# A change to a kernel

A Trainium2 kernel in Tile for eight cores. Each change is traced through the code before it is run; then its result is given, and at the end why.

## The inputs

From the reference program:

~~~python
D_MODEL = 2048
BATCH = 1
SEQ = 1024
DEPTH = 1
PLE_DIM = 256
D_MIX = D_MODEL
D_GLA = D_MIX // 2
D_SB = D_MIX - D_GLA
GLA_HEADS = 4
GLA_DK = (D_GLA // 2) // GLA_HEADS
GLA_DV = D_GLA // GLA_HEADS
GLA_GATE_RANK = 16
GLA_TAU = 16.0
GLA_CHUNK = 64
SB_HEADS = 8
SB_DH = D_SB // SB_HEADS
SB_BLOCK = 128
EPS = 1e-6
GLA_QK = GLA_HEADS * GLA_DK
SPLITS = [GLA_QK, GLA_QK, D_GLA, D_GLA, GLA_GATE_RANK, D_SB, D_SB, D_SB, D_SB]
D_IN = sum(SPLITS)
kernel_name = "hybrid_gla_stickbreaking_parallel_heads"
_drawn_inputs = setup_float32
def setup_float32(seed: int = 0) -> dict:
    key = jax.random.key(0)
    ks = jax.random.split(key, 12)
    f32 = jnp.float32
    x = jax.random.normal(ks[0], (BATCH, SEQ, D_MODEL), f32)
    p = jax.random.normal(ks[1], (DEPTH, BATCH, SEQ, PLE_DIM), f32)
    g_pre = 1.0 + 0.02 * jax.random.normal(ks[2], (DEPTH, D_MODEL), f32)
    w_in = jax.random.normal(ks[3], (DEPTH, D_MODEL, D_IN), f32) * D_MODEL ** -0.5
    w_a2 = jax.random.normal(ks[4], (DEPTH, GLA_GATE_RANK, GLA_QK), f32) * GLA_GATE_RANK ** -0.5
    b_a = 0.1 * jax.random.normal(ks[5], (DEPTH, GLA_QK), f32)
    g_gla_head = 1.0 + 0.02 * jax.random.normal(ks[6], (DEPTH, GLA_DV), f32)
    w_out = jax.random.normal(ks[7], (DEPTH, D_MIX, D_MODEL), f32) * D_MIX ** -0.5
    g_post = 1.0 + 0.02 * jax.random.normal(ks[8], (DEPTH, D_MODEL), f32)
    w_ple_gate = jax.random.normal(ks[9], (DEPTH, D_MODEL, D_MODEL), f32) * D_MODEL ** -0.5
    b_ple_gate = 0.02 * jax.random.normal(ks[10], (DEPTH, D_MODEL), f32)
    w_ple_proj = jax.random.normal(ks[11], (DEPTH, PLE_DIM, D_MODEL), f32) * PLE_DIM ** -0.5
    return {"x": x, "p": p, "g_pre": g_pre, "w_in": w_in, "w_a2": w_a2, "b_a": b_a,
            "g_gla_head": g_gla_head, "w_out": w_out, "g_post": g_post,
            "w_ple_gate": w_ple_gate, "b_ple_gate": b_ple_gate, "w_ple_proj": w_ple_proj}
def setup_float32(seed=0):
    import zlib
    import numpy as np
    out = dict(_drawn_inputs(seed))
    spreads = {}
    factors = {}
    for name, (base, spread) in spreads.items():
        noise = np.random.default_rng([zlib.crc32(name.encode()), seed]).standard_normal(out[name].shape)
        drawn = base * np.exp(spread * noise) if base else spread * noise
        out[name] = __import__('jax').numpy.asarray(drawn.astype(out[name].dtype))
    for name, factor in factors.items():
        out[name] = (out[name] * factor).astype(out[name].dtype)
    return out
def setup_inputs():
    return {k: jnp.asarray(v).astype(jnp.bfloat16) for k, v in setup_float32(0).items()}
~~~

## The kernel

This version passes the check below.

~~~python
import concourse.bass as bass
from concourse import mybir
from concourse.kernels.custom_comms.mesh import (
    tile_mesh_allgather_device,
    tile_mesh_alltoall_device,
)
from contextlib import ExitStack
F32 = mybir.dt.float32
BF = mybir.dt.bfloat16
ACT = mybir.ActivationFunctionType
OP = mybir.AluOpType
GROUPS = [list(range(8))]
P = 128
EPS = 1e-6
KB = 1024
CL = 1e17
def input_shard_spec():
    return {
        "p": (None, None, ("core_a", "core_b", "hbm"), None),
        "w_a2": (None, None, ("core_a", "core_b")),
        "b_a": (None, ("core_a", "core_b")),
        "g_gla_head": (None, "hbm"),
    }
def kernel(tc, ins, outs):
    with ExitStack() as es:
        build(tc, ins, outs, es)
class Filler:
    def __init__(self):
        self.q = []
    def add(self, g):
        self.q.append(g)
    def run(self, n):
        while n > 0 and self.q:
            try:
                next(self.q[0])
                n -= 1
            except StopIteration:
                self.q.pop(0)
    def drain(self):
        self.run(10 ** 9)
    def drain_first(self, k):
        left = len(self.q) - k
        while len(self.q) > max(left, 0):
            try:
                next(self.q[0])
            except StopIteration:
                self.q.pop(0)
def build(tc, ins, outs, es):
    nc = tc.nc
    x, p_in, w_in = ins["x"], ins["p"], ins["w_in"]
    out = outs[0]
    pid = nc.sync.partition_id()
    head = pid // 2
    const = es.enter_context(tc.tile_pool(name="const", bufs=1))
    big = es.enter_context(tc.tile_pool(name="big", bufs=1))
    att = es.enter_context(tc.tile_pool(name="att", bufs=1))
    work = es.enter_context(tc.tile_pool(name="work", bufs=2))
    mmp = es.enter_context(tc.tile_pool(name="mm", bufs=4, space=bass.MemoryType.PSUM))
    zzp = es.enter_context(tc.tile_pool(name="zz", bufs=2, space=bass.MemoryType.PSUM))
    trp = es.enter_context(tc.tile_pool(name="tr", bufs=1, space=bass.MemoryType.PSUM))
    pop = es.enter_context(tc.tile_pool(name="po", bufs=1, space=bass.MemoryType.PSUM))
    def mm(w=512, name="mm"):
        return mmp.tile([P, w], F32, name=name, tag="mm")
    wr = w_in[0].rearrange("(k p) c -> p k c", p=P)
    def wload(dst, off):
        nc.sync.dma_start(out=dst, in_=wr[:, :, bass.ds(off, dst.shape[-1])])
    xt = [big.tile([P, 2048], BF, name=f"x{i}", tag="x", bufs=3, offset=65 * KB) for i in range(8)]
    def xload(i):
        nc.sync.dma_start(out=xt[i][:], in_=x[0, i * P:(i + 1) * P, :])
    wA = big.tile([P, 16, 128], BF, name="wA", offset=52 * KB)
    wB = big.tile([P, 16, 144], BF, name="wB", offset=56 * KB)
    wC = big.tile([P, 16, 128], BF, name="wC", offset=61 * KB)
    wqk = big.tile([P, 16, 256], BF, name="wqk", offset=44 * KB)
    wsg = big.tile([P, 16, 128], BF, name="wsg", offset=40 * KB)
    wgqk = big.tile([P, 16, 256], BF, name="wgqk", offset=32 * KB)
    xT = big.tile([P, 16, 1024], BF, name="xT", offset=0)
    gprow = const.tile([16, P], BF, name="gprow")
    xload(0)
    nc.scalar.dma_start(out=gprow[:], in_=ins["g_pre"][0].rearrange("(k p) -> k p", p=P))
    wload(wA[:], pid * P + 5136)
    xload(1)
    xload(2)
    wload(wB[:, :, 0:128], pid * P + 1024)
    nc.sync.dma_start(out=wB[:, :, 128:144], in_=wr[:, :, 3072:3088])
    xload(3)
    wload(wqk[:, :, 0:128], pid * P + 3088)
    wload(wqk[:, :, 128:256], pid * P + 4112)
    for i in range(4, 8):
        xload(i)
    wa2 = const.tile([16, P], BF, name="wa2")
    nc.scalar.dma_start(out=wa2[:], in_=ins["w_a2"][0])
    ba = const.tile([P, 1], BF, name="ba")
    nc.scalar.dma_start(out=ba[:], in_=ins["b_a"][0].rearrange("(p o) -> p o", o=1))
    wload(wgqk[:, :, 0:128], head * P)
    wload(wgqk[:, :, 128:256], head * P + 512)
    wload(wsg[:], pid * P + 6160)
    wload(wC[:], pid * P + 2048)
    ghead = const.tile([P, P], BF, name="ghead")
    nc.sync.dma_start(out=ghead[:], in_=ins["g_gla_head"][0:1, :].broadcast_to([P, P]))
    wov = ins["w_out"][0].rearrange("(k p) c -> p k c", p=P)
    wos = [big.tile([P, 2048], BF, name=f"wos{k}", offset=(77 + 4 * k) * KB) for k in range(8)]
    for k in range(8):
        nc.sync.dma_start(out=wos[k][:], in_=wov[:, 8 + k, :])
    pin = const.tile([P, 256], BF, name="pin")
    nc.sync.dma_start(out=pin[:], in_=p_in[0, 0])
    wple = big.tile([P, 2, 2048], BF, name="wple", offset=65 * KB)
    nc.sync.dma_start(out=wple[:], in_=ins["w_ple_proj"][0].rearrange("(k p) c -> p k c", p=P))
    ident = const.tile([P, P], BF, name="ident")
    ones_pp = const.tile([P, P], BF, name="ones_pp")
    nc.gpsimd.memset(ones_pp[:], 1.0)
    zreg = nc.gpsimd.to_reg(0.0)
    nc.gpsimd.affine_select(ident[:], ones_pp[:], [[-1, P]], OP.is_equal, zreg, base=0, channel_multiplier=1)
    mhalf = const.tile([P, 4], F32, name="mhalf")
    nc.gpsimd.memset(mhalf[:], -0.5)
    identf = const.tile([P, P], F32, name="identf")
    nc.gpsimd.tensor_copy(identf[:], ident[:])
    onesf = const.tile([P, P], F32, name="onesf")
    nc.gpsimd.memset(onesf[:], 1.0)
    pen0 = work.tile([P, P], BF, name="pen0", bufs=1)
    nc.gpsimd.memset(pen0[:], -1e30)
    pen = const.tile([P, P], BF, name="pen")
    nc.gpsimd.affine_select(pen[:], pen0[:], [[1, P]], OP.is_ge, zreg, base=0, channel_multiplier=-1)
    keep = const.tile([P, P], BF, name="keep")
    nc.gpsimd.affine_select(keep[:], ones_pp[:], [[1, P]], OP.is_ge, zreg, base=0, channel_multiplier=-1)
    zeros = const.tile([P, 1], BF, name="zeros")
    nc.gpsimd.memset(zeros[:], 0.0)
    cmask = const.tile([P, 8, P], BF, name="cmask")
    nc.gpsimd.memset(cmask[:], 1.0)
    nc.gpsimd.memset(cmask[:, :, 0:1], 0.0)
    S = att.tile([P, 8, P], BF, name="S")
    nc.gpsimd.memset(S[:], 0.0)
    vsb = att.tile([P, 8, P], BF, name="vsb")
    vg = att.tile([P, 8, P], BF, name="vg")
    gateg = att.tile([P, 8, P], BF, name="gateg")
    lrT = att.tile([16, 1024], BF, name="lrT")
    lr = att.tile([P, 8, 16], BF, name="lr")
    rs = const.tile([P, 8], F32, name="rs")
    rsp = const.tile([P, 8], F32, name="rsp")
    rsn = const.tile([P, 8], F32, name="rsn")
    rrow = att.tile([P, 1024], F32, name="rrow")
    scale = float(128 ** -0.5)
    def pow_rstd(dst, ssq, n, width, name):
        r = work.tile([P, width], F32, name=name)
        nc.vector.tensor_scalar(r[:], ssq, 1.0 / n, EPS, OP.mult, OP.add)
        nc.gpsimd.tensor_tensor(dst, r[:], mhalf[:, 0:width], OP.pow)
    es.enter_context(tc.manual_schedule(engines={mybir.EngineType.PE}))
    gT = trp.tile([P, 16], BF, name="gTp", tag="tr")
    nc.tensor.transpose(gT[:], gprow[:], ident[0:16, 0:16])
    gpre = const.tile([P, 16], BF, name="gpre")
    nc.vector.tensor_copy(gpre[:], gT[:])
    rr = [None]
    def xprep(i):
        ss = work.tile([P, 1], F32, name="ss")
        junk = big.tile([P, 2048], BF, name="junk", tag="junk", offset=117 * KB)
        nc.scalar.activation(junk[:], xt[i][:], ACT.Square, accum_out=ss[:])
        pow_rstd(rs[:, i:i + 1], ss[:], 2048, 1, "pre")
        nc.gpsimd.tensor_scalar(rsp[:, i:i + 1], rs[:, i:i + 1], scale, None, OP.mult)
        nc.gpsimd.tensor_scalar(rsn[:, i:i + 1], rs[:, i:i + 1], -scale, None, OP.mult)
        for h in range(2):
            tp = zzp.tile([P, 8, P], BF, name="tp", tag="zz")
            for k in range(8):
                nc.tensor.transpose(tp[:, k, :], xt[i][:, (h * 8 + k) * P:(h * 8 + k + 1) * P], ident[:])
            dst = xT[:, h * 8:(h + 1) * 8, i * P:(i + 1) * P]
            nc.vector.tensor_tensor(dst, tp[:], gpre[:, h * 8:(h + 1) * 8].unsqueeze(2).broadcast_to([P, 8, P]), OP.mult)
    def rrow_part(i):
        dg = work.tile([P, P], F32, name="dg")
        nc.vector.tensor_scalar(dg[:], identf[:], rs[:, i:i + 1], None, OP.mult)
        if i % 4 == 0:
            rr[0] = pop.tile([P, 512], F32, name="rr", tag="po")
        nc.tensor.matmul(rr[0][:, (i % 4) * P:(i % 4 + 1) * P], onesf[:], dg[:], start=True, stop=True)
        if i % 4 == 3:
            nc.scalar.copy(rrow[:, (i - 3) * P:(i + 1) * P], rr[0][:])
    def projN(wt, i, width):
        ps = mm(width, "psN")
        for k in range(16):
            nc.tensor.matmul(ps[:], xT[:, k, i * P:(i + 1) * P], wt[:, k, :], start=(k == 0), stop=(k == 15))
        return ps
    def projA(i):
        ps = projN(wA, i, 128)
        nc.scalar.mul(vsb[:, i, :], ps[:], rs[:, i:i + 1])
    def projB(i):
        ps = projN(wB, i, 144)
        nc.scalar.mul(vg[:, i, :], ps[:, 0:128], rs[:, i:i + 1])
        nc.scalar.mul(lr[:, i, :], ps[:, 128:144], rs[:, i:i + 1])
    def genT(wt, c0, n, evac):
        ps = mm(512, "psT")
        for k in range(16):
            nc.tensor.matmul(ps[:], wt[:, k, c0:c0 + P], xT[:, k, n * 512:(n + 1) * 512], start=(k == 0), stop=(k == 15))
            if k % 4 == 3 and k < 15:
                yield
        evac(ps, slice(n * 512, (n + 1) * 512))
        yield
    def allof(g):
        for _ in g:
            pass
    qT = att.tile([P, 1024], BF, name="qT")
    kT = att.tile([P, 1024], BF, name="kT")
    sgT = att.tile([P, 1024], BF, name="sgT")
    gqT = att.tile([P, 1024], BF, name="gqT")
    gkT = att.tile([P, 1024], BF, name="gkT")
    def ev_q(ps, sl):
        nc.scalar.copy(qT[:, sl], ps[:])
    def ev_k(ps, sl):
        nc.vector.tensor_tensor(kT[:, sl], ps[:], rrow[:, sl], OP.mult)
    def ev_gq(ps, sl):
        nc.scalar.mul(gqT[:, sl], ps[:], scale)
    def ev_gk(ps, sl):
        nc.vector.tensor_tensor(gkT[:, sl], ps[:], rrow[:, sl], OP.mult)
    def ev_sg(ps, sl):
        u = work.tile([P, 512], BF, name="u", tag="h1")
        nc.vector.tensor_tensor(u[:], ps[:], rrow[:, sl], OP.mult)
        sg = work.tile([P, 512], BF, name="sgs", tag="h2", bufs=1)
        nc.scalar.activation(sg[:], u[:], ACT.Sigmoid)
        nc.vector.tensor_tensor(sgT[:, sl], u[:], sg[:], OP.mult)
    for i in range(4):
        xprep(i)
        projA(i)
        if i >= 1:
            rrow_part(i - 1)
    rrow_part(3)
    for i in range(4):
        projB(i)
    allof(genT(wqk, 0, 0, ev_q))
    allof(genT(wqk, 128, 0, ev_k))
    for i in range(4, 8):
        xprep(i)
        projA(i)
        projB(i)
        if i >= 5:
            rrow_part(i - 1)
    rrow_part(7)
    tl = trp.tile([16, 1024], BF, name="tl", tag="tr")
    for i in range(8):
        nc.tensor.transpose(tl[:, i * P:(i + 1) * P], lr[:, i, :], ident[:])
    nc.vector.tensor_copy(lrT[:], tl[:])
    allof(genT(wqk, 0, 1, ev_q))
    ba32 = const.tile([P, 1], F32, name="ba32")
    nc.vector.tensor_copy(ba32[:], ba[:])
    a1 = big.tile([P, 1024], F32, name="a1", tag="f4", bufs=2, offset=109 * KB)
    a2 = big.tile([P, 1024], F32, name="a2", tag="f4", bufs=2, offset=109 * KB)
    for n in range(2):
        pa = mm(512, "pa")
        sl = slice(n * 512, (n + 1) * 512)
        nc.tensor.matmul(pa[:], wa2[:], lrT[:, sl], start=True, stop=True)
        nc.scalar.activation(a2[:, sl], pa[:], ACT.Abs, bias=ba32[:, 0:1])
        nc.vector.tensor_scalar(a1[:, sl], pa[:], ba32[:, 0:1], 0.0, OP.add, OP.min)
    nc.scalar.preload_act_table_set("natural_log_exp_and_others")
    nc.scalar.activation(a2[:], a2[:], ACT.Exp, scale=-1.0)
    nc.scalar.activation(a2[:], a2[:], ACT.Ln, bias=1.0)
    nc.vector.tensor_tensor(a1[:], a1[:], a2[:], OP.subtract)
    B = att.tile([P, 8, P], F32, name="B")
    nc.vector.tensor_tensor_scan(B[:].rearrange("p c t -> p (c t)"), cmask[:].rearrange("p c t -> p (c t)"), a1[:], 0.0, OP.mult, OP.add)
    IT = 1.0 / 16.0
    dec = att.tile([P, 8, 1], F32, name="dec")
    nc.scalar.activation(dec[:], B[:, :, P - 1:P], ACT.Exp, scale=IT)
    ei = att.tile([P, 8, P], BF, name="ei")
    nc.scalar.activation(ei[:], B[:], ACT.Exp, scale=IT)
    e0 = att.tile([P, 8, P], BF, name="e0")
    d0 = big.tile([P, 8, P], F32, name="d0", tag="f4", bufs=2, offset=109 * KB)
    nc.vector.tensor_tensor(d0[:], B[:, :, P - 1:P].broadcast_to([P, 8, P]), B[:], OP.subtract)
    nc.scalar.activation(e0[:], d0[:], ACT.Exp, scale=IT)
    eq = att.tile([P, 8, P], BF, name="eq")
    dq = big.tile([P, 8, P], F32, name="dq", tag="f4", bufs=2, offset=109 * KB)
    for s in range(4):
        ref = B[:, :, s * 32 + 15:s * 32 + 16].broadcast_to([P, 8, 32])
        nc.vector.tensor_tensor(dq[:, :, s * 32:(s + 1) * 32], B[:, :, s * 32:(s + 1) * 32], ref, OP.subtract)
    nc.scalar.activation(eq[:], dq[:], ACT.Exp, scale=IT)
    nc.vector.tensor_scalar(eq[:], eq[:], CL, None, OP.min)
    ek = []
    for s in range(4):
        wdt = (s + 1) * 32
        ref = B[:, :, s * 32 + 15:s * 32 + 16].broadcast_to([P, 8, wdt])
        dk = big.tile([P, 8, wdt], F32, name="dk", tag="f4", bufs=2, offset=109 * KB)
        nc.vector.tensor_tensor(dk[:], ref, B[:, :, 0:wdt], OP.subtract)
        e = att.tile([P, 8, wdt], BF, name=f"ek{s}")
        nc.scalar.activation(e[:], dk[:], ACT.Exp, scale=IT)
        nc.vector.tensor_scalar(e[:, :, s * 32:wdt], e[:, :, s * 32:wdt], CL, None, OP.min)
        ek.append(e)
    allof(genT(wqk, 128, 1, ev_k))
    F = Filler()
    for n in range(2):
        F.add(genT(wgqk, 0, n, ev_gq))
        F.add(genT(wgqk, 128, n, ev_gk))
    for n in range(2):
        F.add(genT(wsg, 0, n, ev_sg))
    def genC(i):
        ps = projN(wC, i, 128)
        u = work.tile([P, P], BF, name="uc")
        nc.vector.tensor_scalar(u[:], ps[:], rs[:, i:i + 1], None, OP.mult)
        sg = work.tile([P, P], BF, name="sgc")
        nc.scalar.activation(sg[:], u[:], ACT.Sigmoid)
        gt = work.tile([P, P], BF, name="gtc")
        nc.gpsimd.tensor_tensor(gt[:], u[:], ghead[:], OP.mult)
        nc.vector.tensor_tensor(gateg[:, i, :], gt[:], sg[:], OP.mult)
        yield
    for i in range(8):
        F.add(genC(i))
    pw = att.tile([P, 2048], BF, name="pw")
    def gen_pw():
        tp = trp.tile([P, 2, P], BF, name="tpp", tag="tr")
        for k in range(2):
            nc.tensor.transpose(tp[:, k, :], pin[:, k * P:(k + 1) * P], ident[:])
        pT = const.tile([P, 2, P], BF, name="pT")
        nc.vector.tensor_copy(pT[:], tp[:])
        yield
        for n in range(4):
            ps = mm(512, "pw_ps")
            for k in range(2):
                nc.tensor.matmul(ps[:], pT[:, k, :], wple[:, k, n * 512:(n + 1) * 512], start=(k == 0), stop=(k == 1))
            nc.scalar.copy(pw[:, n * 512:(n + 1) * 512], ps[:])
            yield
    osb = att.tile([P, 8, P], BF, name="osb")
    ws, kaps = {}, {}
    def sb_z(i):
        n = (i + 1) * P
        lq = qT[:, i * P:(i + 1) * P]
        kap = big.tile([P, 1024], F32, name="kap", tag="f4", bufs=2, offset=109 * KB)
        beta = big.tile([P, 1024], BF, name="beta", tag="b2", bufs=2, offset=117 * KB)
        for b in range(0, n, 512):
            e = min(n, b + 512)
            z = zzp.tile([P, 512], F32, name="z", tag="zz")
            last = e == n
            nc.tensor.matmul(z[:, 0:e - b], lq, kT[:, b:e], start=True, stop=not last, skip_group_check=True)
            if last:
                nc.tensor.matmul(z[:, n - P - b:n - b], ident[:], pen[:], start=False, stop=True, skip_group_check=True)
            nc.scalar.activation(kap[:, b:e], z[:, 0:e - b], ACT.Sigmoid, scale=rsn[:, i:i + 1])
            nc.scalar.activation(beta[:, b:e], z[:, 0:e - b], ACT.Sigmoid, scale=rsp[:, i:i + 1])
        R = big.tile([P, 1026], BF, name="R", tag="R", offset=125 * KB)
        nc.gpsimd.memset(R[:, n + 1:n + 2], 1.0)
        nc.vector.tensor_tensor_scan(R[:, 1:n + 1][:, ::-1], kap[:, 0:n][:, ::-1], zeros[:, 0:1].broadcast_to([P, n]), 1.0, OP.mult, OP.add)
        w = big.tile([P, 1024], BF, name="w", tag="w", offset=128 * KB)
        nc.vector.tensor_tensor(w[:, 0:n], beta[:, 0:n], R[:, 2:n + 2], OP.mult)
        ws[i] = w
    wTs = {}
    def sb_t(i):
        w = ws.pop(i)
        tp = trp.tile([P, 8, P], BF, name="tpw", tag="tr")
        for j in range(i + 1):
            nc.tensor.transpose(tp[:, j, :], w[:, j * P:(j + 1) * P], ident[:])
        wT = big.tile([P, 8, P], BF, name="wT", tag="c2", bufs=2, offset=121 * KB)
        nc.scalar.copy(wT[:, 0:i + 1, :], tp[:, 0:i + 1, :])
        wTs[i] = wT
    def sb_pv(i):
        wT = wTs.pop(i)
        po = pop.tile([P, P], F32, name="po", tag="po")
        for j in range(i + 1):
            nc.tensor.matmul(po[:], vsb[:, j, :], wT[:, j, :], start=(j == 0), stop=(j == i))
        nc.scalar.copy(osb[:, i, :], po[:])
    q3 = gqT[:].rearrange("p (c t) -> p c t", c=8)
    k3 = gkT[:].rearrange("p (c t) -> p c t", c=8)
    ksT = att.tile([P, 8, P], BF, name="ksT")
    stb = att.tile([P, 8, P], BF, name="stb")
    def gla_state():
        nc.vector.tensor_tensor(e0[:], k3, e0[:], OP.mult)
        tp = trp.tile([P, 8, P], BF, name="tpk", tag="tr")
        for c in range(8):
            nc.tensor.transpose(tp[:, c, :], e0[:, c, :], ident[:])
        nc.scalar.copy(ksT[:], tp[:])
        yield
        pk = None
        stp = None
        for c in range(7):
            if c % 4 == 0:
                pk = pop.tile([P, 4, P], F32, name="pk", tag="po")
                for d in range(c, min(c + 4, 7)):
                    nc.tensor.matmul(pk[:, d % 4, :], ksT[:, d, :], vg[:, d, :], start=True, stop=True)
            stc = work.tile([P, P], F32, name="stc")
            if c == 0:
                nc.vector.tensor_copy(stc[:], pk[:, 0, :])
            else:
                nc.vector.scalar_tensor_tensor(stc[:], stp[:], dec[:, c, 0:1], pk[:, c % 4, :], OP.mult, OP.add)
            nc.gpsimd.tensor_copy(stb[:, c, :], stc[:])
            stp = stc
            if c == 3:
                yield
        yield
    def gla_scores():
        nc.vector.tensor_tensor(eq[:], q3, eq[:], OP.mult)
        nc.vector.tensor_tensor(ei[:], q3, ei[:], OP.mult)
        for s in range(4):
            wdt = (s + 1) * 32
            nc.vector.tensor_tensor(ek[s][:], k3[:, :, 0:wdt], ek[s][:], OP.mult)
        for hh in range(2):
            S_ps = zzp.tile([P, 4, P], F32, name="S_ps", tag="zz")
            cs = slice(hh * 4, hh * 4 + 4)
            for s in range(4):
                wdt = (s + 1) * 32
                for c in range(4):
                    cc = hh * 4 + c
                    nc.tensor.matmul(S_ps[0:wdt, c, s * 32:wdt], ek[s][:, cc, :], eq[:, cc, s * 32:wdt], start=True, stop=True)
            for s in range(4):
                wdt = (s + 1) * 32
                if s:
                    nc.scalar.copy(S[0:s * 32, cs, s * 32:wdt], S_ps[0:s * 32, :, s * 32:wdt])
                nc.vector.tensor_tensor(S[s * 32:wdt, cs, s * 32:wdt], S_ps[s * 32:wdt, :, s * 32:wdt],
                                        keep[s * 32:wdt, s * 32:wdt].unsqueeze(1).broadcast_to([32, 4, 32]), OP.mult)
            yield
    og = att.tile([P, 8, 130], BF, name="og")
    def gla_out():
        for hh in range(2):
            po = pop.tile([P, 4, P], F32, name="pog", tag="po")
            for c4 in range(4):
                c = hh * 4 + c4
                nc.tensor.matmul(po[:, c4, :], S[:, c, :], vg[:, c, :], start=True, stop=(c == 0))
                if c:
                    nc.tensor.matmul(po[:, c4, :], ei[:, c, :], stb[:, c - 1, :], start=False, stop=True)
            for c4 in range(4):
                c = hh * 4 + c4
                junk2 = work.tile([P, P], BF, name="junk2")
                ssg = work.tile([P, 1], F32, name="ssg")
                nc.scalar.activation(junk2[:], po[:, c4, :], ACT.Square, scale=rs[:, c:c + 1], accum_out=ssg[:])
                nc.gpsimd.tensor_copy(og[:, c, 128:129], ssg[:])
                nc.gpsimd.tensor_tensor(og[:, c, 129:130], ssg[:], og[:, c, 128:129], OP.subtract)
                nc.vector.scalar_tensor_tensor(og[:, c, 0:128], po[:, c4, :], rs[:, c:c + 1], gateg[:, c, :], OP.mult, OP.mult)
            yield
    rsb = att.tile([P, 8, P], BF, name="rsb")
    rg = att.tile([P, 8, 130], BF, name="rg")
    for i in range(10):
        if i < 8:
            sb_z(i)
        F.run(2)
        if 1 <= i < 9:
            sb_t(i - 1)
        F.run(2)
        if i >= 2:
            sb_pv(i - 2)
    of = osb[:].rearrange("p c t -> p (c t)")
    nc.vector.tensor_tensor(of, of, sgT[:], OP.mult)
    tile_mesh_alltoall_device(tc, rsb[:], osb[:], replica_groups=GROUPS)
    for _ in gla_state():
        F.run(1)
    for _ in gla_scores():
        F.run(1)
    F.drain()
    for _ in gla_out():
        pass
    tile_mesh_alltoall_device(tc, rg[:], og[:], replica_groups=GROUPS)
    allof(gen_pw())
    wog = [big.tile([P, 2048], BF, name=f"wog{k}", offset=(44 + 4 * k) * KB) for k in range(8)]
    for k in (0, 1, 2, 3, 4, 5, 6, 7):
        nc.sync.dma_start(out=wog[k][:], in_=wov[:, k, :])
    wgv = ins["w_ple_gate"][0].rearrange("(k p) c -> p k c", p=P)
    wgs = [big.tile([P, 2048], BF, name=f"wg{k}", offset=(4 * k if k < 11 else 109 + 4 * (k - 11)) * KB) for k in range(16)]
    mix = [mm(512, f"mix{n}") for n in range(4)]
    for k in range(8):
        for n in range(4):
            nc.tensor.matmul(mix[n][:], rsb[:, k, :], wos[k][:, n * 512:(n + 1) * 512], start=(k == 0), stop=False)
    for k in range(11):
        nc.sync.dma_start(out=wgs[k][:], in_=wgv[:, k, :])
    xown = big.tile([P, 2048], BF, name="xown", offset=89 * KB)
    nc.sync.dma_start(out=xown[:], in_=x[0, bass.ds(pid * P, P), :])
    gpost = big.tile([P, 2048], BF, name="gpost", offset=93 * KB)
    nc.sync.dma_start(out=gpost[:], in_=ins["g_post"][0:1, :].broadcast_to([P, 2048]))
    bple = big.tile([1, 2048], BF, name="bple", offset=97 * KB)
    nc.sync.dma_start(out=bple[:], in_=ins["b_ple_gate"][0:1, :])
    for k in range(11, 16):
        nc.sync.dma_start(out=wgs[k][:], in_=wgv[:, k, :])
    sq = work.tile([P, 4], F32, name="sq4")
    nc.vector.reduce_sum(sq[:], rg[:, :, 128:130].rearrange("p (h two) o -> p h two o", two=2), axis=mybir.AxisListType.XY)
    rh = work.tile([P, 4], F32, name="rh")
    pow_rstd(rh[:], sq[:], 256, 4, "hd")
    diag = work.tile([P, 4, P], BF, name="diag", bufs=1)
    for h in range(4):
        nc.vector.tensor_scalar(diag[:, h, :], ident[:], rh[:, h:h + 1], None, OP.mult)
    gTt = att.tile([P, 8, P], BF, name="gTt")
    for h in range(2):
        tg = zzp.tile([P, 4, P], F32, name="tg", tag="zz")
        for k in range(4):
            kk = h * 4 + k
            nc.tensor.matmul(tg[:, k, :], rg[:, kk, 0:128], diag[:, kk // 2, :], start=True, stop=True)
        if h == 0:
            nc.vector.tensor_copy(gTt[:, 0:4, :], tg[:])
        else:
            nc.scalar.copy(gTt[:, 4:8, :], tg[:])
    for k in range(8):
        for n in range(4):
            nc.tensor.matmul(mix[n][:], gTt[:, k, :], wog[k][:, n * 512:(n + 1) * 512], start=False, stop=(k == 7))
    s4 = work.tile([P, 4], F32, name="s4")
    for n in range(4):
        jk = work.tile([P, 512], BF, name="jk", tag="h2", bufs=1)
        nc.scalar.activation(jk[:], mix[n][:], ACT.Square, accum_out=s4[:, n:n + 1])
    s1 = work.tile([P, 1], F32, name="s1")
    nc.vector.reduce_sum(s1[:], s4[:], axis=mybir.AxisListType.X)
    rp = work.tile([P, 1], F32, name="rp")
    pow_rstd(rp[:], s1[:], 2048, 1, "post")
    h_sb = big.tile([P, 2048], BF, name="h_sb", offset=77 * KB)
    hT = big.tile([P, 16, P], BF, name="hT", offset=81 * KB)
    for n in range(4):
        sl = slice(n * 512, (n + 1) * 512)
        t1 = work.tile([P, 512], BF, name="t1", tag="h1")
        nc.vector.scalar_tensor_tensor(t1[:], mix[n][:], rp[:, 0:1], gpost[:, sl], OP.mult, OP.mult)
        nc.vector.tensor_tensor(h_sb[:, sl], t1[:], xown[:, sl], OP.add)
        tp = zzp.tile([P, 4, P], BF, name="tph", tag="zz")
        for k in range(4):
            nc.tensor.transpose(tp[:, k, :], h_sb[:, n * 512 + k * P:n * 512 + (k + 1) * P], ident[:])
        nc.scalar.copy(hT[:, n * 4:(n + 1) * 4, :], tp[:])
    y = big.tile([P, 2048], BF, name="y", offset=85 * KB)
    ga = [mm(512, f"ga{n}") for n in range(4)]
    def gate_mm(n, k):
        if k == 0:
            nc.tensor.matmul(ga[n][:], ones_pp[0:1, :], bple[0:1, n * 512:(n + 1) * 512], start=True, stop=False)
        nc.tensor.matmul(ga[n][:], hT[:, k, :], wgs[k][:, n * 512:(n + 1) * 512], start=False, stop=(k == 15))
    def gate_out(n):
        sl = slice(n * 512, (n + 1) * 512)
        sgm = work.tile([P, 512], BF, name="sgm", tag="h1")
        nc.scalar.activation(sgm[:], ga[n][:], ACT.Sigmoid)
        t2 = work.tile([P, 512], BF, name="t2")
        nc.vector.tensor_tensor(t2[:], sgm[:], pw[:, sl], OP.mult)
        nc.vector.tensor_tensor(y[:, sl], t2[:], h_sb[:, sl], OP.add)
    for k in range(16):
        for n in range(2):
            gate_mm(n, k)
    gate_out(0)
    gate_out(1)
    for n in (2, 3):
        for k in range(16):
            gate_mm(n, k)
        gate_out(n)
    every = big.tile([P, 8, 2048], BF, name="every", offset=44 * KB)
    tile_mesh_allgather_device(tc, every[:], y[:], "R p f -> S p R f", replica_groups=GROUPS)
    nc.sync.dma_start(out=out[0].rearrange("(r p) f -> p r f", p=P), in_=every[:])
~~~

## The check

Each version is built for the chip and then run in the instruction-level simulator with its race detector on. The run must end, and the outputs must be finite and agree with the reference within bounds. A version can fail by a data race, a semaphore race, a deadlock, NaN or inf, wrong values, a read of memory that it has not written, or a refusal by the build. The simulator fills memory that was never written with NaN and refuses most reads of bytes that still belong to an earlier tile. Tile gives a tile its slot at its first write; tiles of one tag take their slots in the order in which the code first writes them, while other ready work may be reordered; a deadlock over slots is found when the kernel is built. The race detector takes semaphore waits and drains, with what follows from them, as order. Queue order serves between TensorE's matmuls and transposes, except in the row-tile case below; on another engine it does not order a compute instruction's write after an earlier compute instruction's read, whatever the distance. It also counts as data races, when nothing orders them, two engines on one PSUM bank and 32-partition quadrant, reads included; two matmuls from different row tiles of one tiling mode into one bank and quadrant; and two Pool instructions in which different Q7 cores both read or both write the same 16 partitions, the cores being counted from each operand's start partition. A wait on an engine's compute instruction covers its earlier compute instructions. Most reads of SBUF or PSUM bytes last written under another tensor's name are refused, padding included.

## Change 1, to the kernel above

~~~diff
--- before.py
+++ after.py
@@ -1,9 +1,9 @@
 import concourse.bass as bass
 from concourse import mybir
 from concourse.kernels.custom_comms.mesh import (
-    tile_mesh_allgather_device,
     tile_mesh_alltoall_device,
 )
+from concourse.libnrt import CoreAddress, get_dma_mask_from_physical, logical_to_physical_core_id
 from contextlib import ExitStack
 F32 = mybir.dt.float32
 BF = mybir.dt.bfloat16
@@ -24,6 +24,16 @@
 def kernel(tc, ins, outs):
     with ExitStack() as es:
         build(tc, ins, outs, es)
+def route(arm, dst):
+    base = arm.logical - arm.logical % 8
+    phys = logical_to_physical_core_id(base + dst, arm.node_id_4)
+    to = CoreAddress.from_physical(phys)
+    return to.pnc, to.rid, get_dma_mask_from_physical(arm.pa.phys % 128, phys % 128)
+def route_in(arm, src, dst):
+    base = arm.logical - arm.logical % 8
+    a = logical_to_physical_core_id(base + src, arm.node_id_4)
+    b = logical_to_physical_core_id(base + dst, arm.node_id_4)
+    return get_dma_mask_from_physical(a % 128, b % 128)
 class Filler:
     def __init__(self):
         self.q = []
@@ -507,15 +517,28 @@
         t2 = work.tile([P, 512], BF, name="t2")
         nc.vector.tensor_tensor(t2[:], sgm[:], pw[:, sl], OP.mult)
         nc.vector.tensor_tensor(y[:, sl], t2[:], h_sb[:, sl], OP.add)
-    for k in range(16):
-        for n in range(2):
-            gate_mm(n, k)
-    gate_out(0)
-    gate_out(1)
-    for n in (2, 3):
-        for k in range(16):
-            gate_mm(n, k)
-        gate_out(n)
     every = big.tile([P, 8, 2048], BF, name="every", offset=44 * KB)
-    tile_mesh_allgather_device(tc, every[:], y[:], "R p f -> S p R f", replica_groups=GROUPS)
-    nc.sync.dma_start(out=out[0].rearrange("(r p) f -> p r f", p=P), in_=every[:])
+    ov = out[0].rearrange("(r p) f -> p r f", p=P)
+    with tc.collective(replica_groups=GROUPS, shared_outs=[every[:]], sems=4) as cc:
+        for n in range(4):
+            for k in range(16):
+                gate_mm(n, k)
+            gate_out(n)
+        for arm in tc.SwitchCoreId([mybir.EngineType.Pool], n=512):
+            me = arm.logical % 8
+            if not me:
+                cc.wait_entry_barrier(synchronizes=[every[:, 1:8, :]])
+            for n in range(4):
+                sl = slice(n * 512, (n + 1) * 512)
+                if me:
+                    pnc, rid, mask = route(arm, 0)
+                    cc.remote_dma(every[:, me, sl], y[:, sl], remote_sem=cc.sems[n], pid=pnc, routing_id=rid, dma_engine_mask=mask)
+            for n in range(4):
+                sl = slice(n * 512, (n + 1) * 512)
+                got = 0 if me else sum(bin(route_in(arm, r, 0)).count("1") for r in range(1, 8))
+                if got:
+                    cc.wait_inc(cc.sems[n], got, acquire=[every[:, 1:8, sl]])
+        for n in range(4):
+            sl = slice(n * 512, (n + 1) * 512)
+            nc.sync.dma_start(out=ov[:, 0, sl], in_=y[:, sl])
+            nc.sync.dma_start(out=ov[:, 1:8, sl], in_=every[:, 1:8, sl])
~~~

### Trace

1. The diff, hunk by hunk.
 - Imports: `tile_mesh_allgather_device` goes; three routing helpers come in.
 - `route` and `route_in`: host arithmetic on core ids, giving a core, a routing id and a DMA engine mask.
 - Tail, gate loops: n = 0 and 1 are no longer interleaved; each n runs its 16 k in turn and then `gate_out(n)`. It uses PSUM tiles `ga[0..3]`, tag "mm", and writes `y`.
 - Tail, gather: `every` keeps offset 44 KiB. A collective with four semaphores sends `y` from cores 1 to 7 into `every` and waits on `cc.sems[n]`.
 - Tail, output: one store becomes eight, four from `y` and four from `every[:, 1:8, sl]`.

2. Gate loops. For n = 0, k = 0, the bias matmul has `start=True`, then `hT[:, 0, :]` against `wgs[0]` accumulates; k = 15 has `stop=True`. For n = 3 the trips are the same. Each `ga[n]` is [128, 512] fp32, 2048 bytes, one bank, so a `start` in one bank clears no bits of another; the Trainium skill's PSUM page confines the clear to the output's bank and quadrants. Does the new order break a slot cycle? All four `ga` tiles take the four "mm" slots after `mix[0..3]`, and each `mix[n]` has its last reader in the t1 loop, before any gate matmul. First writes come in order 0, 1, 2, 3. Closed.

3. `gate_out` scratch. `sgm` shares tag "h1" with `t1`, two slots; `t2` has two. Each is read by VectorE in the same call, so a slot is released before its third user. `y[:, sl]` is written in full for n = 0..3 before the switch block in code order. Closed.

4. Senders. For `me` = 1, n = 0: `cc.remote_dma(every[:, 1, 0:512], y[:, 0:512], remote_sem=cc.sems[0], ...)`, destination core 0. For `me` = 4, n = 2: `every[:, 4, 1024:1536]`. For `me` = 7, n = 3: `every[:, 7, 1536:2048]`. Shapes on both sides are [128, 512] bf16. So core 0 receives slots 1 to 7, all four column ranges. Slot 0 is sent by nobody and core 0 reads `y` for it. Data and layout agree on core 0.

5. Semaphore counts. On core 0, `got` sums the popcounts of seven masks, r = 1..7, with `route_in(arm, r, 0)`. The sender's mask in `route` is `get_dma_mask_from_physical(arm.pa.phys % 128, phys % 128)`, the same function with source r and destination 0. If one increment comes per engine in the mask, the amounts agree. Each n has its own semaphore, so the increments of chunk 1 cannot satisfy the wait on chunk 0. The library's increment rule is not printed; nothing in the printed lines contradicts it.

6. Does a core hang? On cores 1 to 7 `got = 0`, so no `wait_inc` is issued there; on core 0 no send is issued. Senders wait on nothing remote in the printed lines. Core 0 waits for seven senders, each of which sends. No cycle appears.

7. The entry barrier. `if not me: cc.wait_entry_barrier(synchronizes=[every[:, 1:8, :]])` runs on core 0 only, which sends nothing. Cores 1 to 7 reach their `remote_dma` with no printed wait on core 0. What do those writes overwrite? `every` is 8 × 2048 × 2 = 32768 bytes per partition, 44 to 76 KiB. `wog[k]` lies at 44 + 4k KiB, k = 0..7, the same 44 to 76 KiB. On core 0 TensorE reads `wog[k]` in the second `mix` loop. The last exchange before that is the alltoall into `rg`, and it precedes those reads, so it does not order them before core r's send. Unless `cc` orders the sender by itself, a fast core 1 can write core 0's slot 1 while core 0 still reads `wog[1]`. The internals of `tc.collective` are left out, so this stays a possible race.

8. Output stores on core 0. `ov[:, 0, sl]` reads `y`, written by `gate_out`. `ov[:, 1:8, sl]` reads slots 1..7, acquired by `wait_inc(..., acquire=[every[:, 1:8, sl]])`. Each of the 1024 rows is written once for each column range. Core 0's output is complete.

9. Output stores on cores 1 to 7. The closing loop stands outside `tc.SwitchCoreId`:
 `nc.sync.dma_start(out=ov[:, 1:8, sl], in_=every[:, 1:8, sl])`
 It carries no condition on `me`, so every core issues it. Who writes `every[:, 1:8, sl]` in core 3's own SBUF? Candidate writers: the removed allgather, which filled every core's `every`, is gone. Core 3's `remote_dma` writes into core 0, since `route(arm, 0)` fixes the target. Every other sender also targets core 0. No local instruction writes `every`. So there is no writer on core 3.

10. What do those bytes hold there? `wog[1]` to `wog[7]` occupy 48 to 76 KiB, exactly slots 1 to 7 of `every`, each loaded by `nc.sync.dma_start(out=wog[k][:], in_=wov[:, k, :])` and not rewritten later on that core. `shared_outs=[every[:]]` declares the tile to the collective but puts no bytes into core 3. The store for n = 0 on core 3 therefore reads 7 × 512 elements per partition last written under the names `wog1` to `wog7`. The check refuses such a read. This holds on cores 1 to 7, on every schedule.

11. A further consequence: `ov[:, 0, sl]` from `y` on core 3 would put core 3's rows into rows 0 to 127. Whether outputs of cores other than 0 are compared is not printed; the read of step 10 comes before that matters.

12. Weighing. The gate loops, PSUM banks, shapes and semaphore amounts close. An open point and a fault remain: the sender-side wait of step 7, which depends on lines of the collective not printed, and the unconditional reads of `every` on seven cores that nobody fills, which the printed lines fix on every schedule. The forecast is a refused read of bytes still belonging to `wog`, with the data race over core 0's `wog` bytes as the second possibility.

Verdict before the run: it reads memory that it has not written, or goes out of bounds (chance of passing: 12 in 100).

### Result

The version read memory that it had not written, or went out of bounds.

~~~text
concourse.bass_interp.WorkerFailure: Worker process crashed during simulation: 2 (exit code 1), 4 (exit code 1), 5 (exit code 1)
Worker 2 raised RuntimeError: Attempt to read data for sbuf tensor every_1845 (id: 257) accessed memory that's potentially conflicting with
- wog1_1642 (line 449, id: 211)
- wog2_1643 (line 449, id: 212)
- wog3_1644 (line 449, id: 213)
- wog4_1645 (debug: Some(O
~~~

## Trying a fix

Steps 9 and 10 found this fault. The cut message has workers 2, 4 and 5 crash; worker 2 reads `every_1845` over `wog1` to `wog4`. The repair confines the `every` store to arms with `got`, on Pool, the engine that the switch already names.

~~~diff
--- before.py
+++ after.py
@@ -539,6 +539,6 @@
                 if got:
                     cc.wait_inc(cc.sems[n], got, acquire=[every[:, 1:8, sl]])
+                    nc.gpsimd.dma_start(out=ov[:, 1:8, sl], in_=every[:, 1:8, sl])
         for n in range(4):
             sl = slice(n * 512, (n + 1) * 512)
             nc.sync.dma_start(out=ov[:, 0, sl], in_=y[:, sl])
-            nc.sync.dma_start(out=ov[:, 1:8, sl], in_=every[:, 1:8, sl])
~~~

Only core 0 now reads `every`, and each store waits for its own arm's count, so no core reads the old `wog` bytes. No memory is added. Two risks remain: the senders may not be ordered after core 0's `wog` reads, as step 7 says, and the outputs of cores 1 to 7, which are incomplete, may be compared. Neither can be settled from printed lines, yet a pass is likelier than not. Chance of passing: 66 in 100.

The patched version passed the check.

The patched version passed but was not run on a chip. The patch cures the fault: cores 1 to 7 no longer read `every`, and core 0's stores wait for their own counts. It gives up only the sync queue for those stores. The unconditional `ov[:, 0, sl]` store remains, so cores 1 to 7 put their own rows in rows 0 to 127 and leave the rest unwritten. No race was reported over step 7's bytes.

## Why change 1 failed

The deciding rule comes from the check: most reads of SBUF or PSUM bytes last written under another tensor's name are refused, and this store's read of `every` is one of them. Before the change the allgather filled `every` on all eight cores, which protected the single closing store. `wait_inc` cannot supply data: it executes nothing by default, and the padding at the join adds a count and no bytes.

On a chip the code shows that cores 1 to 7 would store out-projection weights as rows 128 to 1023 of their own `out`; whether those copies are used is not printed, and no chip was run.

The trace in hindsight. The forecast was right, by the right cause. Steps 9 and 10 decided it, and they hold.

Step 7 was left open on the unprinted collective. The failing run stopped on the read and does not settle it; the patched version keeps the same core-0-only `wait_entry_barrier` and senders with no printed wait, and passed with the race detector on. Step 5's one increment per mask engine was an assumption; the patched version keeps that sum and passed. Step 6 left out that the join pads the other arms' counts, so on cores 1 to 7 the stores after it are not held for arrivals that never come; worker 2 did reach the read. Step 11's store of `y` on every core is also kept, and the check passed with it.

To carry over. When an all-core gather becomes a gather to one core, check that each later read of the gathered tile runs only on that core, or on a core where something else has written those bytes under that tile's name, because the gather leaves the other cores' copies as they were.
